# A change to a kernel

A Trainium2 kernel in Tile for eight cores. Each change is traced through the code before it is run; then its result is given, and at the end why.

## The inputs

From the reference program:

~~~python
D_MODEL = 1024
BATCH = 1
SEQ = 512
DEPTH = 1
CHUNK = 64
HEAD_DIM = 64
A_HEADS = 4
IDX_HEADS = 4
IDX_DIM = 64
TOPK_MAX = 256
A_QBLOCK = 64
B_HEADS = 4
B_PREV_CHUNKS = 8
B_REL_PAST = 256
B_REL_FUTURE = CHUNK - 1
B_REL_SIZE = B_REL_PAST + B_REL_FUTURE + 1
C_HEADS = 4
C_KV_HEADS = 2
WINDOW = 128
C_PREV_CHUNKS = WINDOW // CHUNK - 1
D_HEADS = 4
SB_QBLOCK = 128
T5_BUCKETS = 32
T5_MAX_DIST = 128
T5_HEADS = A_HEADS + C_HEADS
N_BRANCH = 4
BRANCH_WIDTH = 4 * HEAD_DIM
D_FF = -(-(8 * D_MODEL) // (3 * 256)) * 256
ALPHA = (2 * DEPTH) ** 0.25
BETA = (8 * DEPTH) ** -0.25
LN_EPS = 1e-5
NEG_INF = -1e30
IN_WIDTH = sum(IN_SIZES)
kernel_name = 'hybrid_chunk_streaming_block'
_drawn_inputs = setup_float32
def setup_float32(seed: int = 0) -> dict:
    key = jax.random.key(0)
    ks = jax.random.split(key, 14)
    def nrm(k, shape, scale):
        return jax.random.normal(k, shape, jnp.float32) * scale
    return {
        'x': nrm(ks[0], (BATCH, SEQ, D_MODEL), 1.0),
        'w_in': nrm(ks[1], (DEPTH, D_MODEL, IN_WIDTH), D_MODEL ** -0.5),
        'rel_bias_b': nrm(ks[2], (DEPTH, B_REL_SIZE, B_HEADS), 0.5),
        'sinks_c': nrm(ks[3], (DEPTH, C_HEADS), 1.0),
        'w_branch': nrm(ks[4], (DEPTH, N_BRANCH, BRANCH_WIDTH, D_MODEL), BETA * BRANCH_WIDTH ** -0.5),
        'w_out': nrm(ks[5], (DEPTH, D_MODEL, D_MODEL), BETA * D_MODEL ** -0.5),
        'ln_mix_g': 1.0 + nrm(ks[6], (DEPTH, D_MODEL), 0.02),
        'ln_mix_b': nrm(ks[7], (DEPTH, D_MODEL), 0.02),
        'w_ffn_in': nrm(ks[8], (DEPTH, D_MODEL, 2 * D_FF), D_MODEL ** -0.5),
        'w_ffn_out': nrm(ks[9], (DEPTH, D_FF, D_MODEL), BETA * D_FF ** -0.5),
        'ln_ffn_g': 1.0 + nrm(ks[10], (DEPTH, D_MODEL), 0.02),
        'ln_ffn_b': nrm(ks[11], (DEPTH, D_MODEL), 0.02),
        't5_table': nrm(ks[12], (T5_BUCKETS, T5_HEADS), 0.5),
    }
def setup_float32(seed=0):
    import zlib
    import numpy as np
    out = dict(_drawn_inputs(seed))
    spreads = {}
    factors = {'rel_bias_b': 5.977,
     'sinks_c': 22.656,
     'ln_mix_b': 2.751,
     'ln_ffn_g': 8.556,
     'ln_ffn_b': 8.278,
     't5_table': 3.354}
    for name, (base, spread) in spreads.items():
        noise = np.random.default_rng([zlib.crc32(name.encode()), seed]).standard_normal(out[name].shape)
        drawn = base * np.exp(spread * noise) if base else spread * noise
        out[name] = jnp.asarray(drawn.astype(out[name].dtype))
    for name, factor in factors.items():
        out[name] = (out[name] * factor).astype(out[name].dtype)
    return out
def setup_inputs():
    return {k: jnp.asarray(v).astype(jnp.bfloat16) for k, v in setup_float32(0).items()}
~~~

## The kernel

This version passes the check below. Lines that stand in the diff are not repeated here, as marked.

~~~python
import math
import numpy as np
import ml_dtypes
from concourse import mybir
import concourse.bass as bass
from concourse.masks import make_identity
from concourse.kernels.custom_comms.mesh import (
    tile_mesh_allgather_device,
    tile_mesh_alltoall_device,
)
BF = mybir.dt.bfloat16
F = mybir.dt.float32
AF = mybir.ActivationFunctionType
OP = mybir.AluOpType
AX = mybir.AxisListType
ET = mybir.EngineType
G = [list(range(8))]
ALPHA = 2 ** 0.25
EPS = 1e-5
NEG = -1e30
ALLC = ("core_a", "core_b", "hbm")
def input_shard_spec():
    return {
        "x": (None, ALLC, None),
        "w_ffn_out": (None, ALLC, None),
    }
def _bucket(rel):
    n = np.abs(rel)
    large = 8 + (np.log(np.maximum(n, 1).astype(np.float32) / np.float32(8))
                 / np.float32(math.log(16.0)) * np.float32(8)).astype(np.int32)
    large = np.minimum(large, 15)
    return np.where(rel > 0, 16, 0) + np.where(n < 8, n, large)
def _tables():
    u = np.arange(1024)
    sel5 = np.zeros((32, 1024), np.float32)
    sel5[_bucket(np.clip(u - 511, -511, 511)), u] = 1
    k = np.arange(512)
    adm = np.zeros((8, 512), np.float32)
    cm = np.zeros((8, 128), np.float32)
    md = np.zeros((8, 128, 4, 64), np.float32)
    p = np.arange(128)
    for c in range(8):
        adm[c] = np.where(k < 64 * (c + 1), 0.0, NEG)
        for kt in range(4):
            md[c, :, kt, :] = np.where((kt * 128 + p)[:, None] < 64 * c + np.arange(64)[None, :], 0.0, NEG)
    cm[0, :64] = NEG
    cst = np.zeros((5, 128, 128), np.float32)
    q = p % 64
    same = (q[:, None] == q[None, :])
    lo, hi = p < 64, p >= 64
    cst[0] = -1.0 * (p[:, None] >= p[None, :])
    cst[1] = same * lo[:, None] * NEG
    cst[2] = same * hi[:, None] * NEG
    cst[3] = same
    cst[4] = same & ~(lo[:, None] & hi[None, :])
    b = lambda a: np.ascontiguousarray(a.astype(ml_dtypes.bfloat16))
    return dict(sel5=b(sel5), adm=b(adm), cm=b(cm), md=b(md.reshape(8, 128, 256)), cst=b(cst.transpose(1, 0, 2)))
def kernel(tc, ins, outs):
    nc = tc.nc
    x, w_in, wbr, wout = ins["x"], ins["w_in"], ins["w_branch"], ins["w_out"]
    wfi, wfo = ins["w_ffn_in"], ins["w_ffn_out"]
    out = outs[0]
    T = {n: nc.inline_tensor(a, name="tb_" + n) for n, a in _tables().items()}
    spid = nc.sync.partition_id()
    gpid = nc.gpsimd.partition_id()
    dma = nc.sync.dma_start
    mm, act, V_, P_, S_ = nc.tensor.matmul, nc.scalar.activation, nc.vector, nc.gpsimd, nc.scalar
    with tc.sbuf_pool(name="sb", bufs=1) as sb, tc.psum_pool(name="ps", bufs=8) as pp, \
            tc.tile_pool(name="dr", bufs=1, space=bass.MemoryType.DRAM) as dr, \
            tc.manual_schedule(engines={ET.PE, ET.Activation, ET.DVE, ET.Pool, ET.SP}):
        share = dict(og0="al0", og1="al1", x1_0="xT0", x1_1="xT1", zp="wg", sg0="yf1", sg1="yf2", sg2="yf3", t2="ys")
        def st(shape, dt, name):
            return sb.tile(shape, dt, name=name, tag=share.get(name, name))
        def pt(shape, name, dt=F):
            return pp.tile(shape, dt, name=name, tag="ps")
        def wcols(t, c0, n):
            return t[0, :, bass.ds(c0, n)].rearrange("(k p) c -> p k c", p=128)
        def ag(o, i, s):
# ... lines 79 to 104 stand in the diff
        P_.memset(iqz[:], 0.0)
        flip = st([128, 128], BF, "flip")
        P_.memset(flip[:], 0.0)
        for b2 in range(2):
            f = flip[0:64, 0:64] if b2 == 0 else None
            if b2 == 0:
                P_.affine_select(out=f, in_=f, compare_op=OP.not_equal, fill=1.0, base=-63,
                                 pattern=[[1, 64]], channel_multiplier=1)
        admz = st([128, 512], BF, "admz")
        cmz = st([128, 128], BF, "cmz")
        ones = st([128, 128], BF, "ones")
# ... lines 116 to 121 stand in the diff
            nc.tensor.transpose(p[:, k, :], xc[:, 128 * k:128 * k + 128], ident[0:64, 0:64])
        V_.tensor_copy(xcT[:], p[:])
        V_.tensor_copy(flip[64:128, 64:128], flip[0:64, 0:64])
        xT = [st([128, 8, 4, 64], BF, f"xT{h}") for h in range(2)]
        def ag_x(h):
            ag(xT[h][:].rearrange("p r k t -> p r (k t)"), xcT[:, 4 * h:4 * h + 4, :].rearrange("p k t -> p (k t)"), f"x{h}")
        ag_x(0)
# ... lines 129 to 135 stand in the diff
        ag(ikT[:], ikc[:], "i")
        ag_x(1)
# ... lines 138 to 163 stand in the diff
        P_.memset(ones[:], 1.0)
# ... lines 165 to 181 stand in the diff
            ps = pt([128, 2, 256], f"psc{hp}")
            for hh in range(2):
                h = 2 * hp + hh
                for j in range(2):
                    mm(ps[64 * j:64 * j + 64, hh, :], lhsT=iqz[:, h, :], rhs=ikT[:, 4 * j:4 * j + 4, :], start=True, stop=True)
                act(out=rel[:, h, :], in_=ps[:, hh, :], func=AF.Relu)
        for h in range(4):
            V_.scalar_tensor_tensor(out=S[:], in0=rel[:, h, :], scalar=iw[:, h:h + 1],
                                    in1=(adm2[:] if h == 0 else S[:]), op0=OP.mult, op1=OP.add)
        L = st([128, 128], F, "L")
        W = st([128, 256], F, "W")
        def topk(lo, hi):
            for it in range(lo, hi):
                V_.max(out=L[:, 8 * it:8 * it + 8], in_=(S if it == 0 else W)[:])
                if it < 15:
                    V_.match_replace(out=W[:], in_to_replace=L[:, 8 * it:8 * it + 8],
# ... lines 198 to 208 stand in the diff
        P_.tensor_copy(extb[:, 0:255], extb[:, 255:256].broadcast_to([4, 255]))
        P_.tensor_copy(extb[:, 575:1024], extb[:, 574:575].broadcast_to([4, 449]))
        ag(al[0][:], blk[0][:], "b0")
        pq = pt([96, 512], "pqq")
        for k in range(8):
            mm(pq[:], lhsT=wq[:, k, :], rhs=xT[k // 4][:, :, k % 4, :], start=(k == 0), stop=(k == 7))
        qs = st([96, 512], BF, "qs")
        S_.mul(qs[:], pq[:], 0.125)
        qr = st([96, 8, 64], BF, "qr")
        tile_mesh_alltoall_device(tc, qr[:], qs[:].rearrange("p (s t) -> p s t", s=8), "R p S t -> S p R t",
                                  replica_groups=G, stream="q")
        ag(al[1][:], blk[1][:], "b1")
        d5 = dr.tile([8, 1024], BF, name="d5")
# ... lines 222 to 229 stand in the diff
        dma(out=admz[0:1, :], in_=T["adm"][bass.ds(spid, 1), :])
        biA = st([128, 2, 512], BF, "biA")
        biB = st([128, 2, 512], BF, "biB")
        biC = st([128, 2, 128], BF, "biC")
        for t, d, r0, u0, n in ((biB, db, 0, None, 512), (biA, d5, 0, None, 512), (biC, d5, 4, 384, 128)):
            for h2 in range(2):
                a = d[r0 + h2:r0 + h2 + 1, u0:u0 + 8] if u0 is not None else d[r0 + h2:r0 + h2 + 1, bass.ds(448 - spid * 64, 8)]
                src = bass.AP(a.tensor, a.offset, [[1, 64], [2048, 2], [1, n]])
                dma(out=t[64 * h2:64 * h2 + 64, :, :], in_=src)
        dma(out=cmz[0:1, :], in_=T["cm"][bass.ds(spid, 1), :])
# ... lines 240 to 248 stand in the diff
        wo = st([128, 8, 1024], BF, "wo")
# ... lines 250 to 269 stand in the diff
                    r0 = 64 * h2 + 32 * hf
                    P_.tensor_copy(qz[b][r0:r0 + 32, :, 64 * h2:64 * h2 + 64],
                                   qr[32 * bi:32 * bi + 32, 2 * h2 + hf::4, :])
        for pr in range(2):
            for h2 in range(2):
# ... lines 275 to 285 stand in the diff
            for h2 in range(2):
                P_.tensor_copy(kC[64 * h2:64 * h2 + 64, kv, :],
                               al[0][:].rearrange("p r t -> p (r t)")[64 * kv:64 * kv + 64, bass.ds(gpid * 64 + (4 * 512 - 64), 128)])
        P_.tensor_copy(vCT[:], al[1][:].rearrange("p r t -> p (r t)")[:, bass.ds(gpid * 64 + (4 * 512 - 64), 128)])
        nsnk = st([128, 2], F, "nsnk")
        P_.tensor_scalar(out=nsnk[:], in0=snk[:], scalar1=-1.0, scalar2=None, op0=OP.mult)
        d1 = st([128, 128], BF, "d1")
        d2 = st([128, 128], BF, "d2")
        a_hi = float(np.float32(ml_dtypes.bfloat16(ALPHA)))
# ... lines 295 to 301 stand in the diff
        sp = [st([128, 4, 128], BF, f"sp{pr}") for pr in range(2)]
        aT = [st([128, 4, 128], BF, f"aT{pr}") for pr in range(2)]
        pD, plB, plC, plA = {}, {}, {}, {}
        def d_z0(pr, nm, stop):
            p = pt([128, 4, 128], f"{nm}{pr}")
            mm(p[:].rearrange("p k (h q) -> p k h q", h=2), lhsT=ident[:],
               rhs=mneg[:].unsqueeze(2).broadcast_to([128, 4, 2, 64]), start=True, stop=False)
            for kt in range(4):
                mm(p[:, kt, :], lhsT=al[pr][:, 6, 128 * kt:128 * kt + 128], rhs=qz["D"][:, pr, :], start=False, stop=(stop and kt == 3))
            return p
        def d_z(pr):
            p = d_z0(pr, "pZ", True)
            act(out=sp[pr][:], in_=p[:], func=AF.Softplus)
        def vtr(bs, pr):
            p = pt([128, 2, 4, 128], f"pV{bs}{pr}", BF)
            for bi, b in enumerate(bs):
                for kt in range(4):
                    nc.tensor.transpose(p[:, bi, kt, :], al[pr][:, {"A": 1, "B": 3, "D": 7}[b], 128 * kt:128 * kt + 128], ident[:])
            return p
        def b_logits(pr):
            plB[pr] = p = pt([128, 512], f"plB{pr}")
            mm(p[:], lhsT=flip[:], rhs=biB[:, pr, :], start=True, stop=False)
            mm(p[:], lhsT=ones[:], rhs=admz[:], start=False, stop=False)
            mm(p[:], lhsT=qz["B"][:, pr, :], rhs=al[pr][:, 2, :], start=False, stop=True)
        def d_suf(pr):
            pD[pr] = p = d_z0(pr, "pD", False)
            for kt in range(4):
                for k3 in range(kt, 4):
                    mm(p[:, kt, :], lhsT=(ntri if k3 == kt else nones[:]), rhs=sp[pr][:, k3, :],
                       start=False, stop=(kt == 3))
        d_z(0)
# ... lines 333 to 350 stand in the diff
            mxn[nm] = m = st([128, 1], F, "mx" + nm)
# ... lines 352 to 358 stand in the diff
            if sink is not None:
# ... lines 360 to 377 stand in the diff
        V_.tensor_copy(L2[:], L[64:128, :])
        mx = st([64, 128], F, "mx")
        V_.tensor_tensor(out=mx[:], in0=L[0:64, :], in1=L2[:, ::-1], op=OP.max)
        thr = st([128, 1], F, "thr")
        V_.tensor_reduce(out=thr[0:64, :], in_=mx[:], axis=AX.X, op=OP.min)
        V_.tensor_copy(thr[64:128, :], thr[0:64, :])
        lt = st([128, 256], BF, "lt")
        eq = st([128, 256], BF, "eq")
        cnt = st([128, 2], F, "cnt")
        cntb = st([128, 2], BF, "cntb")
        V_.tensor_scalar(out=lt[:], in0=S[:], scalar1=thr[:], scalar2=0.0, op0=OP.is_lt, op1=OP.add, accum_out=cnt[:, 0:1])
        V_.tensor_scalar(out=eq[:], in0=S[:], scalar1=thr[:], scalar2=0.0, op0=OP.is_equal, op1=OP.add, accum_out=cnt[:, 1:2])
        V_.tensor_copy(cntb[:], cnt[:])
        sc = st([128, 256], F, "sc")
        V_.tensor_tensor_scan(out=sc[:], data0=eq[:], data1=eq[:], initial=0.0, op0=OP.add, op1=OP.bypass)
        V_.tensor_tensor(out=sc[:], in0=sc[:], in1=eq[:], op=OP.mult)
        def branch_mm(i):
            p = pt([128, 8, 64], f"py{i}")
            for mt in range(8):
                for pr in range(2):
                    mm(p[:, mt, :], lhsT=wb[:, i, pr, 128 * mt:128 * mt + 128], rhs=oT[:, i, pr, :],
                       start=(pr == 0), stop=(pr == 1))
            return p
        yf = {i: st([128, 8, 64], F, f"yf{i}") for i in (1, 2, 3)}
        ys = st([128, 8, 64], F, "ys")
        poD = pt([128, 2, 64], "poD")
        for pr in range(2):
            for h2 in range(2):
                for kt in range(4):
                    mm(poD[64 * h2:64 * h2 + 64, pr, :], lhsT=Vt["D"][:, pr, kt, 64 * h2:64 * h2 + 64],
                       rhs=aT[pr][:, kt, 64 * h2:64 * h2 + 64], start=(kt == 0), stop=(kt == 3))
        S_.copy(oT[:, 3, :, :], poD[:])
        for pr in range(2):
            plA[pr] = p = pt([128, 512], f"plA{pr}")
            mm(p[:], lhsT=flip[:], rhs=biA[:, pr, :], start=True, stop=False)
            mm(p[:], lhsT=ones[:], rhs=admz[:], start=False, stop=False)
            mm(p[:], lhsT=qz["A"][:, pr, :], rhs=al[pr][:, 0, :], start=False, stop=False)
        pc = pt([128, 1], "pcnt")
        mm(pc[:], lhsT=m1, rhs=cntb[:, 0:1], start=True, stop=False)
        mm(pc[:], lhsT=m2, rhs=cntb[:, 1:2], start=False, stop=True)
        lim = st([128, 1], F, "lim")
        V_.tensor_scalar(out=lim[:], in0=pc[:], scalar1=-384.0, scalar2=0.0, op0=OP.add, op1=OP.max)
# ... lines 420 to 427 stand in the diff
                nc.tensor.transpose(p[:, kt, :], e[nm][:, 128 * kt:128 * kt + 128], ident[:])
# ... lines 429 to 488 stand in the diff
            k0, k1 = 4 * hf, 4 * hf + 4
            V_.tensor_tensor(out=yf0[:, k0:k1, :], in0=py0[:, k0:k1, :], in1=gT[:, 0, k0:k1, :], op=OP.mult)
            V_.tensor_tensor(out=yT[:, k0:k1, :], in0=yf0[:, k0:k1, :], in1=ys[:, k0:k1, :], op=OP.add)
        plv = pt([128, 32], "plv", BF)
        nc.tensor.transpose(plv[:], lnv[:], ident[0:32, 0:32])
        lng = st([128, 4, 8], F, "lng")
        S_.copy(lng[:].rearrange("p a b -> p (a b)"), plv[:])
        pz = pt([128, 8, 64], "pzo")
        mm(pz[:], lhsT=d1[:], rhs=xcT[:], start=True, stop=False)
        mm(pz[:], lhsT=d2[:], rhs=xcT[:], start=False, stop=False)
        for k in range(8):
            for mt in range(8):
                mm(pz[:, mt, :], lhsT=wo[:, k, 128 * mt:128 * mt + 128], rhs=yT[:, k, :], start=False,
                   stop=(k == 7 and mt == 7))
        def ln_sq(pz, lo, hi, nm):
            zb = st([128, hi - lo, 64], BF, f"zb{nm}")
            sq = st([128, hi - lo, 64], BF, f"sq{nm}")
            act(out=sq[:], in_=pz[:, lo:hi, :], func=AF.Square)
            V_.tensor_copy(zb[:], pz[:, lo:hi, :])
            return zb, sq
        def ln_rstd(pst, nm):
            ms = st([128, 64], F, "ms" + nm)
            rs = st([128, 1, 64], F, "rs" + nm)
            mean = st([128, 1, 64], F, "mean" + nm)
            act(out=ms[:], in_=pst[:, 0, :], func=AF.Square)
# ... lines 514 to 521 stand in the diff
        for s, src in enumerate((zb, sq)):
            for k in range(8):
                mm(pst[:, s, :], lhsT=ones1k[:], rhs=src[:, k, :], start=(k == 0), stop=(k == 7))
        mean, rs = ln_rstd(pst, "1")
        t1 = st([128, 8, 64], F, "t1")
        x1c = [st([128, 4, 64], BF, f"x1c{h}") for h in range(2)]
        x1 = [st([128, 8, 4, 64], BF, f"x1_{h}") for h in range(2)]
        for h in range(2):
            k0, k1 = 4 * h, 4 * h + 4
            V_.tensor_tensor(out=t1[:, k0:k1, :], in0=pz[:, k0:k1, :], in1=mean[:].broadcast_to([128, 4, 64]), op=OP.subtract)
            V_.tensor_tensor(out=t1[:, k0:k1, :], in0=t1[:, k0:k1, :], in1=rs[:].broadcast_to([128, 4, 64]), op=OP.mult)
            for k in range(k0, k1):
                if k % 2 == 0:
# ... lines 535 to 542 stand in the diff
                             scalar2=lng[:, 1, k:k + 1], op0=OP.mult, op1=OP.add)
        for h in range(2):
            P_.tensor_tensor(out=x1l[:, 4 * h:4 * h + 4, :], in0=t1[:, 4 * h:4 * h + 4, :], in1=x1c[h][:], op=OP.subtract)
        hT = st([128, 3, 512], BF, "hT")
        MM = (128, 128, 96)
        pf = {}
        for h in range(2):
            for m in range(3):
                for g in range(2):
                    if h == 0:
                        pf[m, g] = pt([128, 512], f"pf{m}{g}")
                    for k4 in range(4):
                        k = 4 * h + k4
                        mm(pf[m, g][0:MM[m], :], lhsT=wf1[:, k, g, 128 * m:128 * m + MM[m]], rhs=x1[h][:, :, k4, :],
                           start=(k == 0), stop=(k == 7))
        for m in range(3):
            sg = st([128, 512], F, f"sg{m}")
            act(out=sg[0:MM[m], :], in_=pf[m, 0][0:MM[m], :], func=AF.Silu)
            V_.tensor_tensor(out=hT[0:MM[m], m, :], in0=pf[m, 1][0:MM[m], :], in1=sg[0:MM[m], :], op=OP.mult)
        pz2 = [pt([128, 2, 64], f"pz2{q}") for q in range(4)]
        for q in range(4):
            h, o = q // 2, 2 * (q % 2)
            mm(pz2[q][:], lhsT=d1[:], rhs=x1c[h][:, o:o + 2, :], start=True, stop=False)
            mm(pz2[q][:], lhsT=d2[:], rhs=x1c[h][:, o:o + 2, :], start=False, stop=False)
            mm(pz2[q][:], lhsT=d1[:], rhs=x1l[:, 2 * q:2 * q + 2, :], start=False, stop=False)
        po2 = {}
        def out_mm(mt, ms):
            if mt not in po2:
                po2[mt] = pt([128, 512], f"po2_{mt}")
            for m in ms:
                mm(po2[mt][:], lhsT=wf2[0:MM[m], m, 128 * mt:128 * mt + 128], rhs=hT[0:MM[m], m, :],
                   start=(m == 0), stop=(m == 2))
        out_mm(0, (0, 1))
        out_mm(1, (0, 1))
        out_mm(2, (0, 1))
        zr = [st([128, 8, 2, 64], BF, f"zr{q}") for q in range(4)]
        zpt = st([128, 4, 2, 512], BF, "zp")
        zp = [zpt[:, q, :, :] for q in range(4)]
        for q in range(4):
            for m2_ in range(2):
                mt = 2 * q + m2_
                out_mm(mt, (2,) if mt < 3 else (0, 1, 2))
                if m2_ == 0:
                    S_.copy(zp[q][:, m2_, :], po2[mt][:])
                else:
                    V_.tensor_copy(zp[q][:, m2_, :], po2[mt][:])
            tile_mesh_alltoall_device(tc, zr[q][:], zp[q].rearrange("p m (s t) -> p m s t", s=8),
                                      "R p m S t -> S p R m t", replica_groups=G, stream=f"z{q}")
        zbs = []
        for q in range(4):
            for r in range(8):
                mm(pz2[q][:], lhsT=ident[:], rhs=zr[q][:, r, :, :], start=False, stop=(r == 7))
            zbs.append(ln_sq(pz2[q], 0, 2, f"2{q}"))
        pst = pt([128, 2, 64], "pst2")
        for s in range(2):
            for q in range(4):
                for k in range(2):
                    mm(pst[:, s, :], lhsT=ones1k[:], rhs=zbs[q][s][:, k, :], start=(q == 0 and k == 0), stop=(q == 3 and k == 1))
        mean, rs = ln_rstd(pst, "2")
        t2 = st([128, 8, 64], F, "t2")
        x2c = st([128, 8, 64], BF, "x2c")
        for h in range(2):
            k0, k1 = 4 * h, 4 * h + 4
            for q in (2 * h, 2 * h + 1):
                V_.tensor_tensor(out=t2[:, 2 * q:2 * q + 2, :], in0=pz2[q][:], in1=mean[:].broadcast_to([128, 2, 64]), op=OP.subtract)
            V_.tensor_tensor(out=t2[:, k0:k1, :], in0=t2[:, k0:k1, :], in1=rs[:].broadcast_to([128, 4, 64]), op=OP.mult)
            for k in range(k0, k1):
                if k % 2 == 0:
                    V_.tensor_scalar(out=x2c[:, k, :], in0=t2[:, k, :], scalar1=lng[:, 2, k:k + 1],
                                     scalar2=lng[:, 3, k:k + 1], op0=OP.mult, op1=OP.add)
                else:
                    act(out=x2c[:, k, :], in_=t2[:, k, :], func=AF.Identity, scale=lng[:, 2, k:k + 1], bias=lng[:, 3, k:k + 1])
            po = pt([64, 4, 128], f"pout{h}", BF)
            for k in range(k0, k1):
                nc.tensor.transpose(po[:, k - k0, :], x2c[:, k, :], ident[:])
            ob = st([64, 512], BF, f"ob{h}")
            (V_.tensor_copy if h == 1 else S_.copy)(ob[:], po[:].rearrange("p k d -> p (k d)"))
            og = st([64, 8, 512], BF, f"og{h}")
            ag(og[:], ob[:], f"o{h}")
            dma(out=out[0, :, 512 * h:512 * h + 512].rearrange("(r p) d -> p r d", p=64), in_=og[:])
~~~

## The check

Each version is built for the chip and then run in the instruction-level simulator with its race detector on. The run must end, and the outputs must be finite and agree with the reference within bounds. A version can fail by a data race, a semaphore race, a deadlock, NaN or inf, wrong values, a read of memory that it has not written, or a refusal by the build. The simulator fills memory that was never written with NaN and refuses most reads of bytes that still belong to an earlier tile. Tile gives a tile its slot at its first write; tiles of one tag take their slots in the order in which the code first writes them, while other ready work may be reordered; a deadlock over slots is found when the kernel is built.

## Change 1, to the kernel above

~~~diff
--- before.py
+++ after.py
@@ -79,26 +79,28 @@
             tile_mesh_allgather_device(tc, o, i, "R p f -> S p R f", replica_groups=G, stream=s)
         xc = st([64, 1024], BF, "xc")
         dma(out=xc[:], in_=x[0, :, :])
-        widx = st([128, 8, 324], BF, "widx")
-        for hf in range(2):
-            dma(out=widx[:, 4 * hf:4 * hf + 4, :],
-                in_=w_in[0, 512 * hf:512 * hf + 512, 768:1092].rearrange("(k p) c -> p k c", p=128))
+        def dep(a, b):
+            tc.add_manual_dep(a.ins if hasattr(a, "ins") else a, (b.ins if hasattr(b, "ins") else b).name,
+                              mybir.DependencyInfo(mybir.DependencyClass.Sync, mybir.DependencyReason.DATA), reason="dma order")
+        wik = st([128, 8, 68], BF, "wik")
+        dma(out=wik[:], in_=w_in[0, :, 1024:1092].rearrange("(k p) c -> p k c", p=128))
+        wiq = st([128, 8, 256], BF, "wiq")
+        dma(out=wiq[:], in_=w_in[0, :, 768:1024].rearrange("(k p) c -> p k c", p=128))
         adm2 = st([128, 256], BF, "adm2")
         for j in range(2):
             dma(out=adm2[64 * j:64 * j + 64, :],
                 in_=T["adm"][bass.ds(spid, 1), 256 * j:256 * j + 256].broadcast_to([64, 256]))
-        off4 = spid * 256 + 256 + 580 * ((spid // 2 + 2) // 3) + 256 * (spid // 4)
-        w4 = st([128, 8, 256], BF, "w4")
-        def load_w4(hf):
-            return dma(out=w4[:, 4 * hf:4 * hf + 4, :],
-                       in_=w_in[0, 512 * hf:512 * hf + 512, bass.ds(off4, 256)].rearrange("(k p) c -> p k c", p=128))
-        load_w4(0)
         sel5 = st([32, 1024], BF, "sel5")
         dma(out=sel5[:], in_=T["sel5"][:, :])
         t5 = st([32, 8], BF, "t5")
         dma(out=t5[:], in_=ins["t5_table"][:, :])
         rb = st([64, 5, 4], BF, "rb")
         dma(out=rb[:], in_=ins["rel_bias_b"][0, :, :].rearrange("(k p) c -> p k c", p=64))
+        off4 = spid * 256 + 256 + 580 * ((spid // 2 + 2) // 3) + 256 * (spid // 4)
+        w4 = st([128, 8, 256], BF, "w4")
+        def load_w4(hf):
+            return dma(out=w4[:, 4 * hf:4 * hf + 4, :],
+                       in_=w_in[0, 512 * hf:512 * hf + 512, bass.ds(off4, 256)].rearrange("(k p) c -> p k c", p=128))
         ident = st([128, 128], BF, "ident")
         make_identity(nc, ident[:])
         iqz = st([128, 4, 64], BF, "iqz")
@@ -116,6 +118,13 @@
         nones = st([128, 128], BF, "nones")
         ones1k = st([128, 128], BF, "ones1k")
         qz = {b: st([128, 2, 128], BF, "qz" + b) for b in "ABCD"}
+        wz = st([128, 512], BF, "wz")
+        P_.memset(wz[:], 0.0)
+        def warm(n, nm):
+            p = pt([128, 512], "pwarm" + nm)
+            for i in range(n):
+                mm(p[:], lhsT=wz[:, 0:128], rhs=wz[:], start=True, stop=True)
+        warm(3, "0")
         xcT = st([128, 8, 64], BF, "xcT")
         p = pt([128, 8, 64], "pxT", BF)
         for k in range(8):
@@ -129,7 +138,7 @@
         pik = pt([128, 64], "pik")
         for k in range(8):
             for j in range(2):
-                mm(pik[64 * j:64 * j + 64, :], lhsT=widx[:, k, 256:320], rhs=xcT[:, k, :], start=(k == 0), stop=(k == 7))
+                mm(pik[64 * j:64 * j + 64, :], lhsT=wik[:, k, 0:64], rhs=xcT[:, k, :], start=(k == 0), stop=(k == 7))
         ikc = st([128, 64], BF, "ikc")
         i_ikc = V_.tensor_copy(ikc[:], pik[:])
         ikT = st([128, 8, 64], BF, "ikT")
@@ -138,26 +147,26 @@
         piq = pt([128, 2, 64], "piq")
         for m in range(2):
             for k in range(8):
-                mm(piq[:, m, :], lhsT=widx[:, k, 128 * m:128 * m + 128], rhs=xcT[:, k, :], start=(k == 0), stop=(k == 7))
+                mm(piq[:, m, :], lhsT=wiq[:, k, 128 * m:128 * m + 128], rhs=xcT[:, k, :], start=(k == 0), stop=(k == 7))
         for h2 in range(2):
             V_.tensor_copy(iqz[64 * h2:64 * h2 + 64, h2::2, :], piq[64 * h2:64 * h2 + 64, :, :])
         piw = pt([128, 4], "piw")
         for j in range(2):
             for k in range(8):
-                mm(piw[64 * j:64 * j + 64, :], lhsT=xcT[:, k, :], rhs=widx[:, k, 320:324], start=(k == 0), stop=(k == 7))
+                mm(piw[64 * j:64 * j + 64, :], lhsT=xcT[:, k, :], rhs=wik[:, k, 64:68], start=(k == 0), stop=(k == 7))
         iw = st([128, 4], F, "iw")
         V_.tensor_copy(iw[:], piw[:])
-        def dep(a, b):
-            tc.add_manual_dep(a.ins if hasattr(a, "ins") else a, (b.ins if hasattr(b, "ins") else b).name,
-                              mybir.DependencyInfo(mybir.DependencyClass.Sync, mybir.DependencyReason.DATA), reason="dma order")
         wq = st([128, 8, 96], BF, "wq")
-        i_w = load_w4(1)
-        dep(i_w, i_ikc)
+        dep(load_w4(0), i_ikc)
+        load_w4(1)
         for i, c0 in enumerate((0, 1092, 1860)):
             dma(out=wq[:, :, 32 * i:32 * i + 32], in_=wcols(w_in, spid * 32 + c0, 32))
+        mneg = st([128, 4, 64], BF, "mneg")
+        dma(out=mneg[:], in_=T["md"][bass.ds(spid, 1), :, :].rearrange("o p (k q) -> p (o k) q", k=4))
         wg = st([128, 8, 512], BF, "wg")
-        for hf in range(2):
+        def load_wg(hf):
             dma(out=wg[:, :, 256 * hf:256 * hf + 256], in_=wcols(w_in, spid * 512 + (3140 + 256 * hf), 256))
+        load_wg(0)
         P_.memset(admz[:], 0.0)
         P_.memset(cmz[:], 0.0)
         P_.memset(nones[:], -1.0)
@@ -165,17 +174,6 @@
         P_.memset(ones1k[:], 1.0 / 1024)
         for b in "DBCA":
             P_.memset(qz[b][:], 0.0)
-        ext5 = st([8, 1024], BF, "ext5")
-        extb = st([4, 1024], BF, "extb")
-        pe5 = [pt([8, 512], f"pe5{h}") for h in range(2)]
-        for h in range(2):
-            mm(pe5[h][:], lhsT=t5[:], rhs=sel5[:, 512 * h:512 * h + 512], start=True, stop=True)
-        peb = pt([4, 320], "peb")
-        for k in range(5):
-            mm(peb[:, 256 - 64 * k:320 - 64 * k], lhsT=rb[:, k, :], rhs=flip[0:64, 0:64], start=True, stop=True)
-        S_.copy(extb[:, 255:575], peb[:])
-        S_.copy(ext5[:, 0:512], pe5[0][:])
-        S_.copy(ext5[:, 512:1024], pe5[1][:])
         rel = st([128, 4, 256], F, "rel")
         S = st([128, 256], F, "S")
         for hp in range(2):
@@ -198,11 +196,25 @@
                                      in_values=(S if it == 0 else W)[:], imm_value=-3e38)
         blk = [st([128, 512], BF, f"blk{m}") for m in range(2)]
         pb = [pt([128, 512], f"p4_{m}") for m in range(2)]
+        def p4(h, m):
+            for k4 in range(4):
+                k = 4 * h + k4
+                mm(pb[m][:], lhsT=w4[:, k, 128 * m:128 * m + 128], rhs=xT[h][:, :, k4, :], start=(k == 0), stop=(k == 7))
+        p4(0, 0)
+        p4(0, 1)
+        ext5 = st([8, 1024], BF, "ext5")
+        extb = st([4, 1024], BF, "extb")
+        pe5 = [pt([8, 512], f"pe5{h}") for h in range(2)]
         for h in range(2):
-            for m in range(2):
-                for k4 in range(4):
-                    k = 4 * h + k4
-                    mm(pb[m][:], lhsT=w4[:, k, 128 * m:128 * m + 128], rhs=xT[h][:, :, k4, :], start=(k == 0), stop=(k == 7))
+            mm(pe5[h][:], lhsT=t5[:], rhs=sel5[:, 512 * h:512 * h + 512], start=True, stop=True)
+        peb = pt([4, 320], "peb")
+        for k in range(5):
+            mm(peb[:, 256 - 64 * k:320 - 64 * k], lhsT=rb[:, k, :], rhs=flip[0:64, 0:64], start=True, stop=True)
+        S_.copy(extb[:, 255:575], peb[:])
+        S_.copy(ext5[:, 0:512], pe5[0][:])
+        S_.copy(ext5[:, 512:1024], pe5[1][:])
+        p4(1, 0)
+        p4(1, 1)
         al = [st([128, 8, 512], BF, f"al{m}") for m in range(2)]
         for m in range(2):
             S_.copy(blk[m][:], pb[m][:])
@@ -222,8 +234,6 @@
         db = dr.tile([4, 1024], BF, name="db")
         dma(out=d5[:], in_=ext5[:])
         dma(out=db[:], in_=extb[:])
-        mneg = st([128, 4, 64], BF, "mneg")
-        dma(out=mneg[:], in_=T["md"][bass.ds(spid, 1), :, :].rearrange("o p (k q) -> p (o k) q", k=4))
         cst = st([128, 5, 128], BF, "cst")
         dma(out=cst[:], in_=T["cst"][:, :, :])
         ntri, ndup, m1, m2 = cst[:, 0, :], [cst[:, 1, :], cst[:, 2, :]], cst[:, 3, :], cst[:, 4, :]
@@ -240,9 +250,7 @@
         snk = st([128, 2], BF, "snk")
         for h2 in range(2):
             dma(out=snk[64 * h2:64 * h2 + 64, :], in_=ins["sinks_c"][0:1, h2::2].broadcast_to([64, 2]))
-        lnv = st([32, 128], BF, "lnv")
-        for i, n in enumerate(("ln_mix_g", "ln_mix_b", "ln_ffn_g", "ln_ffn_b")):
-            dma(out=lnv[8 * i:8 * i + 8, :], in_=ins[n][0, :].rearrange("(k p) -> k p", p=128))
+        load_wg(1)
         wb = st([128, 4, 2, 1024], BF, "wb")
         for i in (3, 1, 2, 0):
             dma(out=wb[:, i, :, :], in_=wbr[0, i, :, :].rearrange("(k p) c -> p k c", p=128))
@@ -250,20 +258,24 @@
         for hf in range(4):
             dma(out=wo[:, 2 * hf:2 * hf + 2, :],
                 in_=wout[0, 256 * hf:256 * hf + 256, :].rearrange("(k p) c -> p k c", p=128))
+        lnv = st([32, 128], BF, "lnv")
+        for i, n in enumerate(("ln_mix_g", "ln_mix_b", "ln_ffn_g", "ln_ffn_b")):
+            dma(out=lnv[8 * i:8 * i + 8, :], in_=ins[n][0, :].rearrange("(k p) -> k p", p=128))
         wf1 = st([128, 8, 2, 352], BF, "wf1")
-        for hf in range(2):
-            for g in range(2):
-                dma(out=wf1[:, 4 * hf:4 * hf + 4, g, :],
-                    in_=wfi[0, 512 * hf:512 * hf + 512, bass.ds(spid * 352 + 2816 * g, 352)].rearrange("(k p) c -> p k c", p=128))
         wf2 = st([128, 3, 1024], BF, "wf2")
-        dma(out=wf2[:, 0:2, :], in_=wfo[0, 0:256, :].rearrange("(k p) c -> p k c", p=128))
-        dma(out=wf2[0:96, 2, :], in_=wfo[0, 256:352, :])
+        def load_wf1(hf):
+            return [dma(out=wf1[:, 4 * hf:4 * hf + 4, g, :],
+                        in_=wfi[0, 512 * hf:512 * hf + 512, bass.ds(spid * 352 + 2816 * g, 352)].rearrange("(k p) c -> p k c", p=128))
+                    for g in range(2)]
+        load_wf1(0)
         gt4 = st([128, 4, 512], BF, "gt4")
-        for m in range(4):
+        def gate(m):
             p = pt([128, 512], f"pg{m}")
             for k in range(8):
                 mm(p[:], lhsT=wg[:, k, 128 * m:128 * m + 128], rhs=xT[k // 4][:, :, k % 4, :], start=(k == 0), stop=(k == 7))
             act(out=gt4[:, m, :], in_=p[:], func=AF.Sigmoid)
+        gate(0)
+        gate(1)
         for bi, b in enumerate("ABC"):
             for h2 in range(2):
                 for hf in range(2):
@@ -275,11 +287,6 @@
                 P_.tensor_scalar(out=qz["D"][64 * h2:64 * h2 + 64, pr, 64 * h2:64 * h2 + 64],
                                  in0=al[pr][64 * h2:64 * h2 + 64, 5, bass.ds(gpid * 64, 64)],
                                  scalar1=0.125, scalar2=None, op0=OP.mult)
-            if pr == 0:
-                gT = st([128, 4, 8, 64], BF, "gT")
-                tile_mesh_alltoall_device(tc, gT[:].rearrange("p i (h m) t -> p (i h) m t", h=2),
-                                          gt4[:].rearrange("p m (s t) -> p m s t", s=8),
-                                          "R p m S t -> S p R m t", replica_groups=G, stream="g")
         kC = st([128, 2, 128], BF, "kC")
         vCT = st([128, 128], BF, "vCT")
         for kv in range(2):
@@ -295,7 +302,7 @@
         a_lo = float(np.float32(ml_dtypes.bfloat16(ALPHA - a_hi)))
         P_.tensor_scalar(out=d1[:], in0=ident[:], scalar1=a_hi, scalar2=None, op0=OP.mult)
         P_.tensor_scalar(out=d2[:], in0=ident[:], scalar1=a_lo, scalar2=None, op0=OP.mult)
-        topk(0, 12)
+        topk(0, 15)
         Vt = {b: st([128, 2, 4, 128], BF, "V" + b) for b in "ABD"}
         Vt["C"] = st([128, 128], BF, "VC")
         oT = st([128, 4, 2, 64], BF, "oT")
@@ -333,18 +340,32 @@
         p = vtr("DB", 0)
         for bi, b in enumerate("DB"):
             S_.copy(Vt[b][:, 0, :, :], p[:, bi, :, :])
-        b_logits(0)
         d_z(1)
-        d_suf(0)
         p = vtr("DB", 1)
         for bi, b in enumerate("DB"):
             S_.copy(Vt[b][:, 1, :, :], p[:, bi, :, :])
+        b_logits(0)
         b_logits(1)
+        gate(2)
+        gate(3)
+        gT = st([128, 4, 8, 64], BF, "gT")
+        tile_mesh_alltoall_device(tc, gT[:].rearrange("p i (h m) t -> p (i h) m t", h=2),
+                                  gt4[:].rearrange("p m (s t) -> p m s t", s=8),
+                                  "R p m S t -> S p R m t", replica_groups=G, stream="g")
+        for pr in range(2):
+            pvA = pt([128, 4, 128], f"pVA{pr}", BF)
+            for kt in range(4):
+                nc.tensor.transpose(pvA[:, kt, :], al[pr][:, 1, 128 * kt:128 * kt + 128], ident[:])
+            S_.copy(Vt["A"][:, pr, :, :], pvA[:])
+        pVC = pt([128, 128], "pVC", BF)
+        nc.tensor.transpose(pVC[:], vCT[:], ident[:])
+        S_.copy(Vt["C"][:], pVC[:])
         pCl = pt([128, 2, 128], "plC")
         for pr in range(2):
             mm(pCl[:, pr, :], lhsT=flip[:], rhs=biC[:, pr, :], start=(pr == 0), stop=False)
             mm(pCl[:, pr, :], lhsT=ones[:], rhs=cmz[:], start=False, stop=False)
             mm(pCl[:, pr, :], lhsT=qz["C"][:, pr, :], rhs=kC[:, pr, :], start=False, stop=(pr == 1))
+        d_suf(0)
         d_suf(1)
         mxn, rsm, e = {}, {}, {}
         def rmax(p, nm, sink=None):
@@ -352,7 +373,7 @@
             V_.tensor_reduce(out=m[:], in_=p, axis=AX.X, op=OP.max, negate=True)
             if sink is not None:
                 V_.tensor_tensor(out=m[:], in0=m[:], in1=sink, op=OP.min)
-        def expo(p, n, nm, sink=None):
+        def expo(p, n, nm, sink=None, rec=True):
             e[nm] = st([128, n], BF, "e" + nm)
             rsm[nm] = s = st([128, 1], F, "sm" + nm)
             act(out=e[nm][:], in_=p, func=AF.Exp, bias=mxn[nm][:], accum_out=s[:])
@@ -360,18 +381,20 @@
                 es = st([128, 1], F, "es" + nm)
                 act(out=es[:], in_=sink, func=AF.Exp, scale=-1.0, bias=mxn[nm][:])
                 V_.tensor_add(s[:], s[:], es[:])
-            V_.reciprocal(s[:], s[:])
+            if rec:
+                V_.reciprocal(s[:], s[:])
         rmax(plB[0][:], "B0")
-        topk(12, 14)
+        expo(plB[0][:], 512, "B0", rec=False)
         rmax(plB[1][:], "B1")
+        expo(plB[1][:], 512, "B1", rec=False)
+        topk(15, 16)
+        for pr in range(2):
+            V_.reciprocal(rsm[f"B{pr}"][:], rsm[f"B{pr}"][:])
+            P_.tensor_scalar(out=e[f"B{pr}"][:], in0=e[f"B{pr}"][:], scalar1=rsm[f"B{pr}"][:], scalar2=None, op0=OP.mult)
+        for pr in range(2):
+            rmax(pCl[:, pr, :], f"C{pr}", nsnk[:, pr:pr + 1])
         for pr in range(2):
             act(out=aT[pr][:], in_=pD[pr][:], func=AF.Exp)
-        expo(plB[0][:], 512, "B0")
-        topk(14, 15)
-        for pr in range(2):
-            rmax(pCl[:, pr, :], f"C{pr}", nsnk[:, pr:pr + 1])
-        expo(plB[1][:], 512, "B1")
-        topk(15, 16)
         for pr in range(2):
             expo(pCl[:, pr, :], 128, f"C{pr}", nsnk[:, pr:pr + 1])
         L2 = st([64, 128], F, "L2")
@@ -420,8 +443,6 @@
         drop = st([128, 256], BF, "drop")
         V_.scalar_tensor_tensor(out=drop[:], in0=sc[:], scalar=lim[:], in1=lt[:], op0=OP.is_gt, op1=OP.add)
         eT = {}
-        def b_norm(pr):
-            S_.mul(e[f"B{pr}"][:], e[f"B{pr}"][:], rsm[f"B{pr}"][:])
         def tr_e(nm, n):
             p = pt([128, n // 128, 128], "pt" + nm, BF)
             for kt in range(n // 128):
@@ -429,60 +450,57 @@
             eT[nm] = st([128, n // 128, 128], BF, "eT" + nm)
             return p
         def pv(po, b, pr):
-            n = "B"
             for h2 in range(2):
                 for kt in range(4):
                     mm(po[64 * h2:64 * h2 + 64, pr, :], lhsT=Vt[b][:, pr, kt, 64 * h2:64 * h2 + 64],
                        rhs=eT[f"{b}{pr}"][:, kt, 64 * h2:64 * h2 + 64], start=(kt == 0), stop=(kt == 3))
-        for pr in range(2):
-            b_norm(pr)
-        py = branch_mm(3)
-        S_.copy(yf[3][:], py[:])
-        poB = pt([128, 2, 64], "poB")
-        for pr in range(2):
-            p = tr_e(f"B{pr}", 512)
-            S_.copy(eT[f"B{pr}"][:], p[:])
-            pv(poB, "B", pr)
-        S_.copy(oT[:, 1, :, :], poB[:])
-        for pr in range(2):
+        def a_sel(pr):
             for j in range(2):
                 mm(plA[pr][:, 256 * j:256 * j + 256], lhsT=ndup[j], rhs=drop[:], start=False, stop=(j == 1))
             rmax(plA[pr][:], f"A{pr}")
             expo(plA[pr][:], 512, f"A{pr}")
             V_.tensor_scalar(out=e[f"A{pr}"][:], in0=e[f"A{pr}"][:], scalar1=rsm[f"A{pr}"][:], scalar2=None, op0=OP.mult)
-        for pr in range(2):
-            pvA = pt([128, 4, 128], f"pVA{pr}", BF)
-            for kt in range(4):
-                nc.tensor.transpose(pvA[:, kt, :], al[pr][:, 1, 128 * kt:128 * kt + 128], ident[:])
-            S_.copy(Vt["A"][:, pr, :, :], pvA[:])
-        pVC = pt([128, 128], "pVC", BF)
-        nc.tensor.transpose(pVC[:], vCT[:], ident[:])
-        S_.copy(Vt["C"][:], pVC[:])
+        poB = pt([128, 2, 64], "poB")
+        for pr in range(2):
+            p = tr_e(f"B{pr}", 512)
+            S_.copy(eT[f"B{pr}"][:], p[:])
+            pv(poB, "B", pr)
+        S_.copy(oT[:, 1, :, :], poB[:])
+        py = branch_mm(3)
+        S_.copy(yf[3][:], py[:])
+        a_sel(0)
+        a_sel(1)
+        P_.tensor_tensor(out=yf[3][:], in0=yf[3][:], in1=gT[:, 3, :, :], op=OP.mult)
+        py = branch_mm(1)
+        poA = pt([128, 2, 64], "poA")
+        p = tr_e("A0", 512)
+        V_.tensor_copy(eT["A0"][:, 0:2, :], p[:, 0:2, :])
+        S_.copy(eT["A0"][:, 2:4, :], p[:, 2:4, :])
+        S_.copy(yf[1][:], py[:])
+        P_.tensor_tensor(out=yf[1][:], in0=yf[1][:], in1=gT[:, 1, :, :], op=OP.mult)
+        P_.tensor_tensor(out=ys[:], in0=yf[3][:], in1=yf[1][:], op=OP.add)
         poC = pt([128, 2, 64], "poC")
         for pr in range(2):
-            S_.mul(e[f"C{pr}"][:], e[f"C{pr}"][:], rsm[f"C{pr}"][:])
-            p = tr_e(f"C{pr}", 128)
-            S_.copy(eT[f"C{pr}"][:], p[:])
+            P_.tensor_scalar(out=e[f"C{pr}"][:], in0=e[f"C{pr}"][:], scalar1=rsm[f"C{pr}"][:], scalar2=None, op0=OP.mult)
+        pc_ = [tr_e(f"C{pr}", 128) for pr in range(2)]
+        for pr in range(2):
+            S_.copy(eT[f"C{pr}"][:], pc_[pr][:])
+        pv(poA, "A", 0)
+        V_.tensor_copy(oT[:, 0, 0, :], poA[:, 0, :])
+        p = tr_e("A1", 512)
+        V_.tensor_copy(eT["A1"][:, 0:2, :], p[:, 0:2, :])
+        S_.copy(eT["A1"][:, 2:4, :], p[:, 2:4, :])
+        for pr in range(2):
             for h2 in range(2):
                 mm(poC[64 * h2:64 * h2 + 64, pr, :], lhsT=Vt["C"][:, 64 * pr:64 * pr + 64],
                    rhs=eT[f"C{pr}"][:, 0, 64 * h2:64 * h2 + 64], start=True, stop=True)
         S_.copy(oT[:, 2, :, :], poC[:])
-        py = branch_mm(1)
-        S_.copy(yf[1][:], py[:])
-        P_.tensor_tensor(out=yf[3][:], in0=yf[3][:], in1=gT[:, 3, :, :], op=OP.mult)
-        P_.tensor_tensor(out=yf[1][:], in0=yf[1][:], in1=gT[:, 1, :, :], op=OP.mult)
-        P_.tensor_tensor(out=ys[:], in0=yf[3][:], in1=yf[1][:], op=OP.add)
-        poA = pt([128, 2, 64], "poA")
-        for pr in range(2):
-            p = tr_e(f"A{pr}", 512)
-            V_.tensor_copy(eT[f"A{pr}"][:, 0:2, :], p[:, 0:2, :])
-            S_.copy(eT[f"A{pr}"][:, 2:4, :], p[:, 2:4, :])
-            pv(poA, "A", pr)
-            V_.tensor_copy(oT[:, 0, pr, :], poA[:, pr, :])
+        pv(poA, "A", 1)
+        V_.tensor_copy(oT[:, 0, 1, :], poA[:, 1, :])
         py2 = branch_mm(2)
-        py0 = branch_mm(0)
         V_.tensor_tensor(out=yf[2][:], in0=py2[:], in1=gT[:, 2, :, :], op=OP.mult)
         V_.tensor_tensor(out=ys[:], in0=ys[:], in1=yf[2][:], op=OP.add)
+        py0 = branch_mm(0)
         yf0 = st([128, 8, 64], F, "yf0")
         yT = st([128, 8, 64], BF, "yT")
         for hf in range(2):
@@ -514,8 +532,7 @@
             V_.tensor_copy(mean[:, 0, :], pst[:, 0, :])
             V_.tensor_tensor(out=ms[:], in0=pst[:, 1, :], in1=ms[:], op=OP.subtract)
             V_.tensor_scalar(out=ms[:], in0=ms[:], scalar1=0.0, scalar2=EPS, op0=OP.max, op1=OP.add)
-            act(out=ms[:], in_=ms[:], func=AF.Ln)
-            act(out=rs[:, 0, :], in_=ms[:], func=AF.Exp, scale=-0.5)
+            P_.tensor_scalar(out=rs[:, 0, :], in0=ms[:], scalar1=-0.5, scalar2=None, op0=OP.pow)
             return mean, rs
         zb, sq = ln_sq(pz, 0, 8, "1")
         pst = pt([128, 2, 64], "pst1")
@@ -535,8 +552,16 @@
                     V_.tensor_scalar(out=x1c[h][:, k - k0, :], in0=t1[:, k, :], scalar1=lng[:, 0, k:k + 1],
                                      scalar2=lng[:, 1, k:k + 1], op0=OP.mult, op1=OP.add)
                 else:
-                    act(out=x1c[h][:, k - k0, :], in_=t1[:, k, :], func=AF.Identity, scale=lng[:, 0, k:k + 1], bias=lng[:, 1, k:k + 1])
+                    i_x1 = act(out=x1c[h][:, k - k0, :], in_=t1[:, k, :], func=AF.Identity, scale=lng[:, 0, k:k + 1], bias=lng[:, 1, k:k + 1])
             ag(x1[h][:].rearrange("p r k t -> p r (k t)"), x1c[h][:].rearrange("p k t -> p (k t)"), f"y{h}")
+            if h == 0:
+                warm(16, "w1")
+                nc.scalar.preload_act_table_set("silu_and_others")
+                for i_ in load_wf1(1):
+                    dep(i_, i_x1)
+            else:
+                dma(out=wf2[:, 0:2, :], in_=wfo[0, 0:256, :].rearrange("(k p) c -> p k c", p=128))
+                dma(out=wf2[0:96, 2, :], in_=wfo[0, 256:352, :])
         x1l = st([128, 8, 64], BF, "x1l")
         for k in range(8):
             P_.tensor_scalar(out=t1[:, k, :], in0=t1[:, k, :], scalar1=lng[:, 0, k:k + 1],
~~~

### Trace

1. The diff, hunk by hunk.
   - Loads: `widx` splits into `wik` [128,8,68] and `wiq` [128,8,256]. `dep` moves up, and the `w4` load moves behind it.
   - New `wz` and `warm`, with PSUM tile `pwarm0` in tag "ps".
   - `pik`, `piq` and `piw` read the new names. `mneg` loads earlier and the second half of `wg` later.
   - The `pe5`/`peb` block moves between the halves of `p4`.
   - `lnv`, `wf1` and `wf2` loads move. Gates 0 and 1 run early, gates 2 and 3 late, with the "g" exchange after them.
   - `b_logits` and `d_suf` change places, and the A and C value transposes move up.
   - `expo` gains `rec`; B and C normalisation goes to Pool.
   - The A/B/C tail is reordered. `ln_rstd` uses Pool `pow`. Layer norm 1 gains `warm(16,"w1")`, a table preload and late weight loads.

2. Split weights. The old index-key columns 256:320 of a window starting at 768 are 1024:1088. `wik[:, k, 0:64]` is the same range, and `wik[:, k, 64:68]` is 1088:1092, the old 320:324. `wiq` holds 768:1024; m=0 reads 0:128 and m=1 reads 128:256. Bytes per partition are 8·324·2 = 5184 before and 1088+4096 = 5184 after. The only growth is `wz`, 1024 bytes.

3. Who writes `wz` before `warm(3, "0")` reads it? `P_.memset(wz[:], 0.0)` fills all 512 columns, and Tile orders PE behind it. The output is [128,512] fp32, 2048 bytes, one bank. Each matmul has start=True and nothing reads the result, so its slot comes back after the last matmul. PE writes land in issue order by the Trainium skill's PSUM page, so the repeated writes are ordered.

4. Does `dep(load_w4(0), i_ikc)` form a cycle? `i_ikc` needs `pik`, hence `wik`, `xcT` and `ident`. `wik` and `xc` are issued on SP before the held load. `sel5`, `t5` and `rb` precede it too. SP stalls until `ikc` exists, then sends both `w4` halves, `wq`, `mneg` and the first half of `wg`. Nothing that `ikc` needs is behind the stall.

5. Do `p4` groups survive the insertion? `p4(0,m)` covers k=0..3 with start at k=0, and `p4(1,m)` covers k=4..7 with stop at 7. Between them PE writes `pe50`, `pe51` and `peb`, which are other PSUM tiles and so other banks. The `has_written` bits of the `pb` banks are untouched. `extb` and `ext5` are still written ahead of `P_.tensor_copy(extb...)` and the d5/db stores.

6. Does a gate read an unloaded half of `wg`? `load_wg(0)` fills columns 0:256; gates 0 and 1 read 0:128 and 128:256. `load_wg(1)` fills 256:512 and is written before gates 2 (256:384) and 3 (384:512). The tag mates `zp`, `x1_0` and `x1_1` are first written far later. The exchange "g" follows all four Sigmoid writes to `gt4`, so none of its slices is missing.

7. Can Pool stall a producer behind "g"? Pool has already issued the `qz` fills, `kC`, `vCT`, `nsnk`, `d1` and `d2`. Gate 3 needs `wg`, `xT` and a PSUM slot. SP's loads ahead of `load_wg(1)` need `ext5`, `extb` and the `admz`/`cmz` memsets, all earlier in Pool order. No edge returns to Pool.

8. PSUM slots in the middle. First writes run: plB0, plB1, pg2, pg3, pVA0, pVA1, pVC, plC, pD0, pD1. Five stay open: plB0, plB1, plC, pD0, pD1. Even if pD0 had to take plB0's slot, plB0 is released by `rmax` and `expo` of B0. On ACT those stand before the `aT` exponentials, and on DVE they wait for `topk(0,15)`, which needs only `S`. pD1 against plB1 is the same. Then poD, plA0, plA1 and pcnt follow, with `aT` freeing the pD tiles. No cycle.

9. PSUM slots in the tail: ptB0, poB, ptB1, py3, py1, ptA0, ptC0, ptC1, poA, ptA1, poC, py2, py0. plA0 and plA1 are freed by `expo` in `a_sel`, before py1. `tr_e("C")` waits on Pool's scaling of `e["C"]`, which stands behind the `yf[1]` product on Pool. That product waits on ACT's copy of py1, behind the A0 copy, whose transposes precede C on PE. The chain runs forward only.

10. Is B normalised once and before use? `rec=False` leaves the raw sums; after `topk(15,16)` DVE takes each reciprocal, and Pool scales `e["B0"]` and `e["B1"]`, all SBUF operands. `tr_e` comes later in code. The sums have no sink, so nothing else is missing. For C, `expo` keeps `rec=True`, and `nsnk` exists before its `rmax`. `topk` coverage is 0..14 then 15, and iteration 14 still writes `W`.

11. Shared-bank accesses in `poA`: DVE copies `poA[:, 0, :]` while PE later writes pr=1 in the same bank. Would they collide? Both touch one tile and Tile serialises same-bank accesses by two engines. The pr=1 start clears bits, not data, and pr=0's groups have stopped. `Vt["A"]`, `Vt["C"]`, `gT` and `oT` slices each have a writer before their first reader.

12. `ln_rstd`: `ms` is clamped at 0 and EPS added, so pow −0.5 is of a positive number and equals exp(−0.5·ln). Input and output are fp32 in SBUF, reachable by Pool. The Trainium skill does not say whether Pool takes `pow`; nothing printed forbids it.

13. Layer norm 1 tail. `i_x1` is k=3 at h=0, written earlier in the code, and it needs nothing behind these loads, so the `load_wf1(1)` wait can be met. `wf1[:, 4:8]` is read only at h=1 of `pf`, and `wf2` is written before `out_mm`. For slots, pzo and pst1 are being drained by DVE/ACT without PE, `pwarmw1` frees itself, and six `pf` tiles follow: at most seven held with pzo. `pz2` and `po2` demand is unchanged. The preload names the set for the coming Silu; Identity is a cheap filler in every set by the skill's ScalarE page.

14. Weighing. No fault followed from any step. The riskiest new access is gates 2 and 3 reading the late half of `wg` and feeding the moved exchange; `load_wg(1)`, placed ahead in the code, closes it. The residual doubt is the builder's acceptance of `pow` on Pool and of the preload. The forecast is that the version passes.

Verdict before the run: it passes the check (chance of passing: 83 in 100).

### Result

The version was refused by the build.

~~~text
AssertionError: tensor_scalar on nc.gpsimd: op0=pow and op1=bypass must each be one of bypass, add, subtract, mult, max, min, is_equal, is_gt, is_ge, is_le, is_lt, the Pool engine's TENSOR_SCALAR op set (neuron-cc: NCC_IXCG966 "Instruction engine check failed (Pool)"; a bit-vector op pair is a Vector-engine-only form there, NCC_IBIR766). not_equal and the bit-vector ops run on nc.vector.tensor_scalar; divide, pow, mod and abs_max on neither engine's tensor_scalar
~~~

## Trying a fix

Step 12 of the trace weighed this instruction and its doubt proves to be the fault: in `ln_rstd`, `P_.tensor_scalar(... op0=OP.pow)` carries the `op0=pow` that the message refuses on nc.gpsimd, with `op1=bypass` as the unset second operation. The message says pow is taken on neither engine's `tensor_scalar`, so moving the line to `V_` would not cure it. The repair must supply (ms)^-0.5 by accepted operations. The two ScalarE lines that the change removed, Ln and then Exp with scale -0.5, do that. No other printed line uses pow, and the other new Pool `tensor_scalar` lines use `OP.mult`, which is in the listed set.

~~~diff
--- before.py
+++ after.py
@@ -533,5 +533,6 @@
             V_.tensor_tensor(out=ms[:], in0=pst[:, 1, :], in1=ms[:], op=OP.subtract)
             V_.tensor_scalar(out=ms[:], in0=ms[:], scalar1=0.0, scalar2=EPS, op0=OP.max, op1=OP.add)
-            P_.tensor_scalar(out=rs[:, 0, :], in0=ms[:], scalar1=-0.5, scalar2=None, op0=OP.pow)
+            act(out=ms[:], in_=ms[:], func=AF.Ln)
+            act(out=rs[:, 0, :], in_=ms[:], func=AF.Exp, scale=-0.5)
             return mean, rs
         zb, sq = ln_sq(pz, 0, 8, "1")
~~~

Both layer norms again compute exp(-0.5·ln(ms)) on a value of at least EPS, in the form that passed before, so no pow remains. The patch adds no tile, and ScalarE waits only for earlier DVE work, so it adds no cycle. What the refusal may have hidden is the build's view of `preload_act_table_set`, the 1024 bytes of `wz`, or the reordered PSUM slots. The slot count found no circle, so a pass is likely. Chance of passing: 82 in 100.

The patched version passed the check.

The run confirms that the build accepts Ln followed by Exp in `ln_rstd`, and that the outputs of the whole reordered kernel agree with the reference. It tests no other hunk alone, and the patched version was not run on a chip. The patch cures the fault for the check. It gives up one part of the change, the move of the inverse square root from ScalarE to Pool. The printed code shows no other place to mend.

## Why change 1 failed

The rule that decides the case comes from the build: it checks the operation code of a Pool `tensor_scalar` against a fixed set, and shapes, dtypes, memory and ordering play no part. Before the change both steps of the inverse square root were ScalarE activations, `AF.Ln` and `AF.Exp` with `scale=-0.5`, so the rule never applied to these lines.

On a chip. The build refuses this version, so no program exists and nothing reaches a chip.

The trace in hindsight. Step 12 went wrong. It came to the exact line, tested that `ms` is positive and that both operands are fp32 in SBUF, and then closed on the absence of a rule: "nothing printed forbids it." Step 14 named `pow` on Pool as part of the residual doubt, yet forecast a pass. Its other doubt, the table preload, did not come true: the patched version keeps the preload and passed.

The printed code gave a warning, though not the list. Every other printed Pool `tensor_scalar` uses `OP.mult` alone, as in the scaling of `qz["D"]`, `nsnk`, `d1` and `d2`, or `OP.mult` with `OP.add` in the layer norm. This was the only `OP.pow` in the printed code, put in place of two activations that worked.

Step 13's count, "at most seven held with pzo", stands. `pzo`, `pst1`, `pwarmw1` and six `pf` tiles are nine first writes for eight slots, but the `pf` matmuls need `x1[0]`, which is made only after ACT and DVE have read `pst1`, and `pwarmw1` is free after its own last matmul. That did not bear on this result. Step 7 is wrong in one clause: `ext5` is not in Pool order, since the two `S_.copy` lines on ScalarE write it. Those copies and the ScalarE work ahead of them wait only for work written before "g", so its conclusion is unchanged.

To carry over. When a change moves arithmetic to a Pool `tensor_scalar`, check each operation code against the Pool operation set that the message lists, besides memory, dtype and range; `pow` is refused there and on the Vector engine's `tensor_scalar` too.
